# A change to a kernel

A Trainium2 kernel in Tile for eight cores. Each change is traced through the code before it is run; then its result is given, and at the end why.

## The inputs

From the reference program:

~~~python
D_MODEL = 1024
BATCH = 1
SEQ = 1024
DEPTH = 1
D_MIX = D_MODEL
M_HEADS = 4
M_DH = 96
M_W = M_HEADS * M_DH
M_CHUNK = 64
M_CONV = 4
A_HEADS = 6
A_KV = 2
A_DH = 64
A_W = A_HEADS * A_DH
A_KVW = A_KV * A_DH
WINDOW = 128
S_HEADS = 4
S_DH = 64
S_W = S_HEADS * S_DH
S_BLOCK = 128
EPS = 1e-6
SPLITS = (M_W, M_W, M_HEADS, M_HEADS, M_W,
          A_W, A_KVW, A_KVW, A_W,
          S_W, S_W, S_W, S_W)
N_IN = int(sum(SPLITS))
OFFSETS = tuple(int(o) for o in np.cumsum(SPLITS)[:-1])
kernel_name = "hymba_style_mlstm_swa_stickbreak"
_drawn_inputs = setup_float32
def setup_float32(seed: int = 0) -> dict:
    key = jax.random.key(0)
    ks = jax.random.split(key, 20)
    nrm = jax.random.normal
    f32 = jnp.float32
    d = D_MODEL
    return {
        "x": nrm(ks[0], (BATCH, SEQ, d), f32),
        "c": nrm(ks[1], (BATCH, d), f32),
        "w_mod": nrm(ks[2], (DEPTH, d, 3 * d), f32) * (0.5 * d ** -0.5),
        "b_mod": nrm(ks[3], (DEPTH, 3 * d), f32) * 0.02,
        "g_pre": 1.0 + 0.05 * nrm(ks[4], (DEPTH, d), f32),
        "g_post": 1.0 + 0.05 * nrm(ks[5], (DEPTH, d), f32),
        "w_in": nrm(ks[6], (DEPTH, d, N_IN), f32) * d ** -0.5,
        "m_conv_w": nrm(ks[7], (DEPTH, M_CONV, M_W), f32) * M_CONV ** -0.5,
        "m_conv_b": nrm(ks[8], (DEPTH, M_W), f32) * 0.02,
        "m_wq": nrm(ks[9], (DEPTH, M_HEADS, M_DH, M_DH), f32) * M_DH ** -0.5,
        "m_wk": nrm(ks[10], (DEPTH, M_HEADS, M_DH, M_DH), f32) * M_DH ** -0.5,
        "m_b_i": nrm(ks[11], (DEPTH, M_HEADS), f32) * 0.1,
        "m_b_f": 3.0 + 0.5 * nrm(ks[12], (DEPTH, M_HEADS), f32),
        "m_norm_g": 1.0 + 0.05 * nrm(ks[13], (DEPTH, M_W), f32),
        "m_skip": 1.0 + 0.05 * nrm(ks[14], (DEPTH, M_W), f32),
        "a_sinks": nrm(ks[15], (DEPTH, A_HEADS), f32) * 0.5,
        "w_out": nrm(ks[16], (DEPTH, D_MIX, d), f32) * D_MIX ** -0.5,
    }
def setup_float32(seed=0):
    import zlib
    import numpy as np
    out = dict(_drawn_inputs(seed))
    spreads = {}
    factors = {'g_post': 3.543,
     'm_conv_b': 7.75,
     'm_b_i': 200.0,
     'm_norm_g': 5.603,
     'm_skip': 8.0,
     'a_sinks': 140.601}
    for name, (base, spread) in spreads.items():
        noise = np.random.default_rng([zlib.crc32(name.encode()), seed]).standard_normal(out[name].shape)
        drawn = base * np.exp(spread * noise) if base else spread * noise
        out[name] = __import__('jax').numpy.asarray(drawn.astype(out[name].dtype))
    for name, factor in factors.items():
        out[name] = (out[name] * factor).astype(out[name].dtype)
    return out
def setup_inputs():
    return {k: jnp.asarray(v).astype(jnp.bfloat16) for k, v in setup_float32(0).items()}
~~~

## The kernel

This version passes the check below. Parts that the changes do not touch are left out, as marked.

~~~python
import numpy as np
import ml_dtypes
import concourse.bass as bass
from concourse import masks
from concourse import mybir
from concourse.libnrt import PhysicalAddress, logical_to_physical_core_id
from concourse.kernels.custom_comms.operand import get_peer_info
BF = mybir.dt.bfloat16
F32 = mybir.dt.float32
ALU = mybir.AluOpType
ACTF = mybir.ActivationFunctionType
AX = mybir.AxisListType
CORES = ("core_a", "core_b", "hbm")
GROUPS = [list(range(8))]
EPS = 1e-6
SLOPES = [2.0 ** (-8.0 * (n + 1) / 6.0) for n in range(6)]
O_MU, O_MV, O_MI, O_MZ = 0, 384, 768, 776
O_AQ, O_AK, O_AV, O_AZ = 1160, 1544, 1672, 1800
O_SQ, O_SK, O_SV, O_SZ = 2184, 2440, 2696, 2952
def input_shard_spec():
    return {
        "w_mod": (None, CORES, None),
        "c": (None, CORES),
    }
def _peer(arm, r):
    logical = arm.logical - arm.logical % 8 + r
    d = PhysicalAddress.from_phys(logical_to_physical_core_id(logical, arm.node_id_4), node_id=arm.node_id_4)
    mask = get_peer_info(arm.pa, d).peer_dma_mask
    return d, mask, bin(mask).count("1")
# ... lines 30 to 61 left out
def kernel(tc, ins, outs):
    nc = tc.nc
    V, A, P, T, SP = nc.vector, nc.scalar, nc.gpsimd, nc.tensor, nc.sync
# ... lines 65 to 70 left out
    with tc.sbuf_pool(name="sb", bufs=1) as sb, tc.psum_pool(name="ps", bufs=1) as pp:
        def tile(shape, dt, name, bufs=1, tag=None):
            return sb.tile(shape, dt, name=name, tag=tag or name, bufs=bufs)
        cnt = [0]
        def pst(shape, dt=F32, tag="mm", bufs=None):
            cnt[0] += 1
            return pp.tile(shape, dt, name=f"{tag}{cnt[0]}", tag=tag, bufs=bufs or {"mm": 2, "x": 5, "acc": 1}[tag])
        def after(b, a):
            b, a = getattr(b, "ins", b), getattr(a, "ins", a)
            tc.add_manual_dep(b, a.name, mybir.DependencyInfo(mybir.DependencyClass.NoSync, mybir.DependencyReason.DATA), reason="order")
            return b
        ms = tc.manual_schedule()
        ms.__enter__()
        zer = tile([128, 128], BF, "zer")
        zer5 = tile([128, 512], BF, "zer5")
        V.memset(zer5[:], 0.0)
        V.memset(zer[:], 0.0)
        xb2 = tile([128, 2, 1024], BF, "xb2")
        rowsA = tile([32, 128], BF, "rowsA")
        ident_ = tile([128, 128], BF, "ident_")
        ident = ident_[:]
        negones_ = tile([128, 128], BF, "negones_")
        negones = negones_[:]
        V.memset(negones, -1.0)
        rowsG = tile([8, 128], BF, "rowsG")
        r8 = lambda ap: ap.rearrange("o (j p) -> (o j) p", p=128)
        ccol = tile([128, 1], BF, "ccol")
        wm = tile([128, 3072], BF, "wm")
        wmv = ins["w_mod"][0]
        trin_ = tile([128, 128], BF, "trin_")
        trin = trin_[:]
        A.dma_start(out=ccol[:], in_=ins["c"].rearrange("o p -> p o"))
        A.dma_start(out=wm[:, 0:1024], in_=wmv[:, 0:1024])
        A.dma_start(out=wm[:, 1024:2048], in_=wmv[:, 1024:2048])
        A.preload_act_table_set("silu_and_others")
        P.dma_start(out=rowsA[8:32], in_=r8(ins["b_mod"]))
        P.dma_start(out=rowsA[0:8], in_=r8(ins["g_pre"]))
        masks.make_identity(nc, ident)
        rowsB = tile([28, 96], BF, "rowsB")
        P.dma_start(out=rowsB[0:16], in_=ins["m_conv_w"][0].rearrange("k (g c) -> (k g) c", c=96))
        P.dma_start(out=rowsB[16:20], in_=ins["m_conv_b"].rearrange("o (g c) -> (o g) c", c=96))
        P.dma_start(out=rowsB[20:24], in_=ins["m_norm_g"].rearrange("o (g c) -> (o g) c", c=96))
        P.dma_start(out=rowsB[24:28], in_=ins["m_skip"].rearrange("o (g c) -> (o g) c", c=96))
        P.dma_start(out=rowsG[:], in_=r8(ins["g_post"]))
        wi = ins["w_in"][0].rearrange("(k p) c -> p k c", p=128)
        bulk = []
        late = []
        def loads2():
            held = late[1:]
            late.clear()
            for args in held:
                bulk_dma(*args)
        def bulk_dma(o, i, depth=680000):
            if late:
                late.append((o, i, depth))
                return
            size = 2 if o.dtype == BF else 4
            for n_ in o.shape:
                size *= n_
            d = SP.dma_start(out=o, in_=i)
            ahead = 0
            for d0, s0 in reversed(bulk):
                if ahead >= depth:
                    tc.add_manual_dep(d.ins, d0.ins.name, mybir.DependencyInfo(mybir.DependencyClass.Sync, mybir.DependencyReason.DATA), reason="bulk depth")
                    break
                ahead += s0
            bulk.append((d, size))
        def xload(b, who):
            xv = ins["x"][0, bass.ds(who * 128, 128)].rearrange("(t h) d -> h t d", h=2)
            for hh in range(2):
                bulk_dma(xb2[64 * hh:64 * hh + 64, b], xv[hh])
        xload(1, pid)
        xload(0, prv)
        def wload(name, c0, n, parts=2):
            w = tile([128, 8, n], BF, name)
            st = 8 // parts
            for a in range(parts):
                bulk_dma(w[:, st * a:st * a + st], wi[:, st * a:st * a + st, c0:c0 + n])
            return w
        bif = tile([128, 2, 4], BF, "bif")
        wG = wload("wG", O_MI, 8, 1)
        wS = wload("wS", O_SQ, 512, 8)
        flg = tile([128, 1], F32, "flg")
        bulk_dma(flg[:], tabs["flg"][bass.ds(nz, 1)].rearrange("o p c -> (o p) c"))
        f8 = tile([8, 144], F32, "f8")
        bulk_dma(f8[:], tabs["f8"][:, :])
        ident8, stril8, ones8 = f8[:, 0:8], f8[:, 8:16], f8[:, 16:144]
        erow = f8[:, 16:144]
        perm = tile([128, 128], F32, "perm")
        bulk_dma(perm[:], tabs["perm"][:, :])
        wMu = wload("wMu", O_MU, 384, 4)
        wqk = tile([96, 2, 4, 96], BF, "wqk")
        bulk_dma(wqk[:, 0], ins["m_wq"][0].rearrange("g d e -> d g e"))
        bulk_dma(wqk[:, 1], ins["m_wk"][0].rearrange("g d e -> d g e"))
        wMv = wload("wMn", O_MV, 384, 4)
        relt = tile([128, 256], BF, "relt")
        bulk_dma(relt[:], tabs["relt"][bass.ds(nz, 1)].rearrange("o p c -> (o p) c"))
        snk = tile([128, 6], BF, "snk")
        bulk_dma(snk[:], ins["a_sinks"][0:1, :].partition_broadcast(128).rearrange("p o f -> p (o f)"))
        mmask = tile([128, 2, 128], BF, "mmask")
        bulk_dma(mmask[:], tabs["mmask"][bass.ds(h, 1)].rearrange("o p (b t) -> (o p) b t", b=2))
        wA = wload("wA", O_AQ, 640, 4)
        wSv = wload("wSv", O_SV, 256, 2)
        bulk_dma(wm[:, 2048:3072], wmv[:, 2048:3072])
        wZm = wload("wZm", O_MZ, 384, 4)
        wZs = wload("wZs", O_SZ, 256, 2)
        wZa = wload("wZa", O_AZ, 384, 4)
        smask = tile([128, 4, 128], BF, "smask")
        bulk_dma(smask[:], tabs["smask"][bass.ds(h, 1)].rearrange("o p (b t) -> (o p) b t", b=4))
        bulk_dma(trin, tabs["trin"][:, :])
        wo = ins["w_out"][0]
        wo_as = tile([128, 5, 1024], BF, "wo_as")
        wo_m = tile([96, 4, 1024], BF, "wo_m")
        wov = wo[384:1024].rearrange("(b p) d -> p b d", p=128)
        wov2 = wo[0:384].rearrange("(g p) d -> p g d", p=96)
        for b in range(5):
            bulk_dma(wo_as[:, b:b + 1], wov[:, b:b + 1], 200000)
        late.append(None)
        for gg in range(4):
            bulk_dma(wo_m[:, gg:gg + 1], wov2[:, gg:gg + 1], 200000)
        mhalf = tile([128, 4], F32, "mhalf")
        V.memset(mhalf[:], -0.5)
        gmod = tile([128, 8], F32, "gmod")
        epsc = tile([128, 1], F32, "epsc")
        V.memset(epsc[:], EPS)
        onesr = tile([128, 128], F32, "onesr")
        V.memset(onesr[:], 1.0)
        onesb = tile([128, 128], BF, "onesb")
        V.memset(onesb[:], 1.0)
        vMs = tile([128, 8, 97], BF, "vMs")
        V.memset(vMs[:, :, 96:97], 1.0)
        moda = tile([128, 8, 16], F32, "moda")
        gMs, gMr = [tile([128, 8, 2], F32, n) for n in ("gMs", "gMr")]
        qkMs, qkMr = [tile([96, 8, 192], BF, n) for n in ("qkMs", "qkMr")]
        vMr = tile([128, 8, 97], BF, "vMr")
        qkSs, qkSr = [tile([64, 8, 192], BF, n) for n in ("qkSs", "qkSr")]
        vSs, vSr = [tile([128, 8, 40], F32, n) for n in ("vSs", "vSr")]
        ymS, ymr = [tile([96, 8, 64], BF, n) for n in ("ymS", "ymr")]
        ysS, ysr = [tile([128, 8, 64], BF, n) for n in ("ysS", "ysr")]
        shared = [moda, gMr, qkMr, vMr, qkSr, vSr, ymr, ysr]
        cc_ctx = tc.collective(replica_groups=GROUPS, shared_outs=[s_[:] for s_ in shared], sems=8)
        cc = cc_ctx.__enter__()
        def coll(k, out_ap, in_ap, **pat):
            inc = cc.remote_dma_broadcast_einops(out_ap, in_ap, remote_sem=cc.sems[k], **pat)
            trig = cc.last_trigger
            cc.wait_inc(cc.sems[k], inc, acquire=[out_ap])
            return trig
        A2A = dict(rearrange="R p S f -> S p R f")
        S = {}
        def keep_warm(n, tag="acc"):
            if S.get("live") is not None:
                live = S["live"]
                for _ in range(n):
                    T.matmul(live, zer[:], zer5[:, 0:live.shape[1]], start=False, stop=False, skip_group_check=True)
                return
            warm = pst([128, 512], tag=tag)
            for _ in range(n):
                T.matmul(warm[:], zer[:], zer5[:], start=True, stop=True, skip_group_check=True)
        keep_warm(6)
        A.activation(ccol[:], ccol[:], ACTF.Silu)
        A.preload_act_table_set("natural_log_exp_and_others")
        tps = pst([128, 32], BF)
        T.transpose(tps[:], rowsA[:], ident[0:32, 0:32])
        colA = tile([128, 32], F32, "colA")
        V.tensor_copy(colA[:], tps[:])
        V.tensor_scalar(colA[:, 8:32], colA[:, 8:32], 0.125, None, ALU.mult)
        V.tensor_scalar(colA[:, 16:24], colA[:, 16:24], 0.125, None, ALU.add)
        mps = pst([128, 16])
        for j in range(16):
            T.matmul(mps[:, j:j + 1], wm[:, 128 * j:128 * (j + 1)], ccol[:], start=True, stop=True)
        junk = tile([128, 1024], BF, "junk")
        ssx = tile([128, 3], F32, "ssx")
        rx = tile([128, 2], F32, "rx")
        xn = tile([128, 2, 1024], BF, "xn")
        KD = 5
        xo = [pst([128, KD, 128], BF, tag="x"), pst([128, 8 - KD, 128], BF, tag="x")]
        tl = {1: [xo[k // KD][:, k % KD] for k in range(8)]}
        modm = tile([128, 16], F32, "modm")
        hT = tile([128, 8, 2, 128], BF, "hT")
        gs = tile([128, 8], F32, "gs")
        modf = tile([128, 16], F32, "modf")
        def norm1(b):
            if b == 0:
                A.activation(junk[:], xb2[:, b], ACTF.Square, accum_out=ssx[:, b:b + 1])
            else:
                A.activation(junk[:, 0:640], xb2[:, b, 0:640], ACTF.Square, accum_out=ssx[:, b:b + 1])
                V.scalar_tensor_tensor(junk[:, 640:1024], xb2[:, b, 640:1024], 1.0, xb2[:, b, 640:1024], ALU.mult, ALU.mult, accum_out=ssx[:, 2:3])
                V.tensor_tensor(ssx[:, b:b + 1], ssx[:, b:b + 1], ssx[:, 2:3], ALU.add)
            A.activation(rx[:, b:b + 1], ssx[:, b:b + 1], ACTF.Ln, bias=epsc[:], scale=1.0 / 1024)
            A.activation(rx[:, b:b + 1], rx[:, b:b + 1], ACTF.Exp, scale=-0.5)
        def norm2(b):
            V.tensor_scalar(xn[:, b], xb2[:, b], rx[:, b:b + 1], None, ALU.mult)
        def norm3(b, tiles):
            for k in range(8):
                T.transpose(tiles[k], xn[:, b, 128 * k:128 * (k + 1)], ident)
        def modulate(b, tiles, ks, act):
            for k in ks:
                if act:
                    A.activation(hT[:, k, b], tiles[k], ACTF.Identity, bias=modf[:, k:k + 1], scale=gs[:, k:k + 1])
                else:
                    V.tensor_scalar(hT[:, k, b], tiles[k], gs[:, k:k + 1], modf[:, k:k + 1], ALU.mult, ALU.add)
        V.tensor_tensor(modm[:], mps[:], colA[:, 8:24], ALU.add)
        norm1(1)
        tpb = pst([96, 28], BF)
        T.transpose(tpb[:], rowsB[:], ident[0:28, 0:28])
        tpg = pst([128, 8], BF)
        T.transpose(tpg[:], rowsG[:], ident[0:8, 0:8])
        keep_warm(2)
        cdiag = tile([96, 4, 4, 96], BF, "cdiag")
        def cdiags(gg):
            P.tensor_tensor(cdiag[:, gg], ident[0:96, 0:96].unsqueeze(1).to_broadcast([96, 4, 96]), cw[:, gg].unsqueeze(2).to_broadcast([96, 4, 96]), ALU.mult)
        coll(0, moda[:], modm[:], repeat="R p f -> S p R f")
        P.dma_start(out=bif[:, 0], in_=ins["m_b_i"][0:1, :].partition_broadcast(128).rearrange("p o f -> p (o f)"))
        P.dma_start(out=bif[:, 1], in_=ins["m_b_f"][0:1, :].partition_broadcast(128).rearrange("p o f -> p (o f)"))
        V.tensor_scalar(xn[:, 1], xb2[:, 1], rx[:, 1:2], None, ALU.mult)
        colB = tile([96, 28], F32, "colB")
        V.tensor_copy(colB[:], tpb[:])
        V.tensor_scalar(colB[:, 20:24], colB[:, 20:24], 0.5, None, ALU.mult)
        V.tensor_scalar(colB[:, 24:28], colB[:, 24:28], 0.25, None, ALU.mult)
        cw = colB[:, 0:16].rearrange("p (k g) -> p g k", k=4)
        colG = tile([128, 8], BF, "colG")
        V.tensor_copy(colG[:], tpg[:])
        norm3(1, tl[1])
        norm1(0)
        cdiags(0)
        keep_warm(5)
        V.tensor_reduce(modf[:], moda[:].rearrange("p r f -> p f r"), AX.X, ALU.add)
        V.tensor_tensor(gs[:], modf[:, 8:16], colA[:, 0:8], ALU.mult)
        modulate(1, tl[1], range(0, KD), False)
        modulate(1, tl[1], range(KD, 8), True)
        def proj(ps, lhs, rhs):
            for k in range(8):
                T.matmul(ps, lhs(k), rhs(k), start=(k == 0), stop=(k == 7))
# ... lines 304 to 307 left out
        def prev_t():
            xp = [pst([128, KD, 128], BF, tag="x"), pst([128, 8 - KD, 128], BF, tag="x")]
            tl[0] = [xp[k // KD][:, k % KD] for k in range(8)]
            norm3(0, tl[0])
        def g_proj():
            psg = pst([128, 8])
            proj(psg[:], own, lambda k: wG[:, k])
            gsrc = psg[:].rearrange("p (q g) -> p g q", q=2).unsqueeze(2).to_broadcast([128, 4, 2, 2])
            bsrc = bif[:].rearrange("p q g -> p g q").unsqueeze(2).to_broadcast([128, 4, 2, 2])
            V.tensor_tensor(gh(gMs[:]), gsrc, bsrc, ALU.add)
            coll(1, gMr[:], gMs[:], **A2A)
        def mv_proj():
            S["n"] = psn = pst([128, 384])
            proj(psn[:], own, lambda k: wMv[:, k])
        def mv_evict():
            A.copy(gh(vMs[:])[:, :, 0, 0:96], S["n"][:].rearrange("p (g w) -> p g w", g=4))
        def hu_own():
            V.tensor_copy(hU[:, :, :, 2:66], hT[:, :, 1].rearrange("p k (q t) -> p k q t", q=2))
        def prev_d():
            modulate(0, tl[0], range(0, KD), False)
        def prev_a():
            modulate(0, tl[0], range(KD, 8), True)
        def hu_halo():
            V.tensor_scalar(hU[:, :, :, 0:2], hT[:, :, 0].rearrange("p k (q t) -> p k q t", q=2)[:, :, :, 62:64], flg[:], None, ALU.mult)
        qkv = qkSs[:].rearrange("p (b e h) f -> p b e h f", e=2, h=2)
        def sq_proj():
            S["sq"] = psq_ = pst([128, 2, 128], tag="x")
            for b in range(2):
                proj(psq_[:, b], lambda k: wS[:, k, 128 * b:128 * b + 128], own)
        def sk_proj():
            S["sk"] = psk_ = pst([128, 2, 128], tag="x")
            for b in range(2):
                proj(psk_[:, b], lambda k: wS[:, k, 256 + 128 * b:256 + 128 * b + 128], own)
        def sq_evict():
            for e in range(2):
                rows = slice(64 * e, 64 * e + 64)
                A.copy(qkv[:, :, e, :, 128:192], S["sq"][rows].rearrange("p b (h t) -> p b h t", h=2))
        def sk_evict():
            for e in range(2):
                rows = slice(64 * e, 64 * e + 64)
                V.tensor_scalar(qkv[:, :, e, 0, 0:128], S["sk"][rows], 0.125, None, ALU.mult)
            V.tensor_copy(gh(qkSs[:])[:, :, 1, 0:128], gh(qkSs[:])[:, :, 0, 0:128])
            coll(4, qkSr[:], qkSs[:], **A2A)
        def sv_proj():
            S["sv"] = psv = pst([128, 256])
            proj(psv[:], own, lambda k: wSv[:, k])
        def sv_evict():
            A.copy(gh(vSs[:, :, 0:32].bitcast(BF)), S["sv"][:].rearrange("p (g w) -> p g w", g=4).unsqueeze(2).to_broadcast([128, 4, 2, 64]))
            coll(5, vSr[:], vSs[:], **A2A)
        def g_gate():
            gps = pst([128, 8])
            for j in range(8):
                T.matmul(gps[:, j:j + 1], wm[:, 2048 + 128 * j:2048 + 128 * (j + 1)], ccol[:], start=True, stop=True)
            V.tensor_tensor(vSs[:, :, 32:40], gps[:].unsqueeze(1).to_broadcast([128, 8, 8]), colA[:, 24:32].unsqueeze(1).to_broadcast([128, 8, 8]), ALU.add)
        NP = 4
        PW = 1024 // NP
        zts = [tile([128, 7, PW], BF, f"zt{q}", tag=("wS", "zt1", "zt2", "zt3")[q]) for q in range(NP)]
        yf = tile([8, 128], F32, "yf")
        yc = tile([8, 128], F32, "yc")
# ... lines 367 to 381 left out
        def gate0():
            S["g"] = gps = pst([8, 2, 128])
            for q in range(2):
                T.matmul(gps[:, q], gMr[:, :, q], perm[:], start=True, stop=True)
        def gate1():
            gps = S["g"]
            A.activation(yc[:], gps[:, 1], ACTF.Exp, scale=-1.0)
            A.activation(yc[:], yc[:], ACTF.Ln, bias=1.0)
            V.tensor_scalar(yf[:], gps[:, 1], -1.0, None, ALU.mult)
            V.tensor_copy(li[:], gps[:, 0])
            V.memset(msc[:, 0:1], 0.0)
        def gate2():
            V.scalar_tensor_tensor(nlf[:], yf[:], 40.0, yc[:], ALU.max, ALU.min)
            V.tensor_tensor_scan(nB[:], ones8, nlf[:], 0.0, ALU.mult, ALU.add)
            ops_ = pst([8, 1])
            T.matmul(ops_[:], stril8, nB[:, 127:128], start=True, stop=True)
            V.scalar_tensor_tensor(av_[:], nB[:], ops_[:], li[:], ALU.add, ALU.add)
            V.tensor_tensor_scan(Mg[:], ones8, av_[:], -1e30, ALU.mult, ALU.max)
            V.tensor_scalar(nBh[:], half_t(nB[:]), ops_[:], None, ALU.add)
        def gate3():
            mps1 = pst([1, 8])
            T.matmul(mps1[:], Mg[:, 127:128], ident8, start=True, stop=True)
            V.tensor_tensor_scan(msc[:, 1:9], ones8[0:1, 0:8], mps1[:], 0.0, ALU.mult, ALU.max)
        def gate4():
            mps2 = pst([8, 1])
            T.matmul(mps2[:], msc[:, 0:8], onesr[0:1, 0:1], start=True, stop=True)
            V.tensor_scalar(Mh[:], half_t(Mg[:]), mps2[:], None, ALU.max)
            V.tensor_tensor(mm_[:], Mh[:], nBh[:], ALU.subtract)
        def gate_b():
            V.tensor_tensor(blk[:], Mh[:].unsqueeze(1).to_broadcast([8, 8, 64]), ident8.unsqueeze(2).to_broadcast([8, 8, 64]), ALU.mult)
        def gate5():
            mrp = pst([128, 8, 64], tag="x")
            T.matmul(mrp[:].rearrange("p r t -> p (r t)"), erow[:, 0:128], blk[:].rearrange("p r t -> p (r t)"), start=True, stop=True)
            aps = pst([128, 16], tag="x")
            for q in range(2):
                T.matmul(aps[64 * q:64 * q + 64, 0:8], av_[:].rearrange("r (t q) -> r q t", q=2)[:, q], ident8, start=True, stop=True)
                T.matmul(aps[64 * q:64 * q + 64, 8:12], mm_[:], ident8.rearrange("k (i q) -> k q i", q=2)[:, q], start=True, stop=True)
            A.copy(Mrow[:].rearrange("p i t -> p (i t)"), mrp[:].rearrange("p r t -> p (r t)"))
            V.tensor_copy(acol[:], aps[:, 0:12])
            V.tensor_scalar(emn[:], acol[:, 8:12], -1.0, 40.0, ALU.mult, ALU.min)
        def gate6():
            for b in range(2):
                V.scalar_tensor_tensor(argd[:, b], Mrow[:], -1.0, mmask[:, b].unsqueeze(1).to_broadcast([128, 4, 128]), ALU.mult, ALU.add)
        uT = tile([96, 4, 3, 66], BF, "uT")
        cu = tile([96, 4, 128], BF, "cu")
        cue = tile([96, 4, 128], F32, "cue")
        U = {}
        def u_head(gg):
            if gg % 2 == 0:
                U[gg // 2] = pst([96, 2, 2, 66], tag="x")
            proj(U[gg // 2][:, gg % 2], lambda k: wMu[:, k, 96 * gg:96 * gg + 96], lambda k: hU[:, k])
        def u_evict(b):
            A.copy(uT[:, 2 * b:2 * b + 2, 0:2], U[b][:])
        def u_shift():
            V.tensor_copy(uT[:, :, 2, 0:65], uT[:, :, 0, 1:66])
        def conv(b):
            if b == 0:
                U["c"] = psc = pst([96, 4, 128])
                T.matmul(psc[:], rowsB[:], ident[0:28, 16:20].unsqueeze(2).to_broadcast([28, 4, 128]), start=True, stop=False, skip_group_check=True)
            psc = U["c"]
            for gg in (2 * b, 2 * b + 1):
                for kk in range(4):
                    o = 2 + (kk - 3) // 2
                    c = (kk + 1) % 2
                    T.matmul(psc[:, gg], cdiag[:, gg, kk], uT[:, gg, c:c + 2, o:o + 64], start=False, stop=(kk == 3), skip_group_check=True)
        def conv_act():
            A.activation(cue[:], U["c"][:], ACTF.Tanh, scale=0.5)
        def conv_fin():
            V.scalar_tensor_tensor(cu[:], cue[:], 1.0, U["c"][:], ALU.add, ALU.mult)
        def qk_mm():
            U["q"] = pst([96, 4, 128], tag="x")
            U["k"] = pst([96, 4, 128], tag="x")
            for gg in range(4):
                T.matmul(U["q"][:, gg], wqk[:, 0, gg], cu[:, gg], start=True, stop=True)
            for gg in range(4):
                T.matmul(U["k"][:, gg], wqk[:, 1, gg], cu[:, gg], start=True, stop=True)
        def qk_evict():
            A.activation(gh(qkMs[:])[:, :, :, 128:192], U["q"][:].rearrange("p g (h t) -> p g h t", h=2), ACTF.Identity, scale=float(0.5 * 96 ** -0.5))
        def qk_evict2():
            V.tensor_scalar(gh(qkMs[:])[:, :, 0, 0:128], U["k"][:], 0.5, None, ALU.mult)
            V.tensor_copy(gh(qkMs[:])[:, :, 1, 0:128], gh(qkMs[:])[:, :, 0, 0:128])
            coll(3, qkMr[:], qkMs[:], **A2A)
        LAY = (
# ... lines 465 to 470 left out
        OFF = {7: (0, 128), 6: (128, 128), 5: (256, 256), 4: (512, 256), 2: (768, 384), 3: (1152, 384), 1: (1536, 512), 0: (2048, 512)}
        WHERE = {}
# ... lines 473 to 479 left out
        X = {}
# ... lines 481 to 483 left out
        def st_z(b):
            X[b] = x_ = pst([128, 512], tag="x")
            if b == 0:
                T.matmul(x_[:], ident, smask[:].rearrange("p b t -> p (b t)"), start=True, stop=False, skip_group_check=True)
            for j, o, c, n in LAY[b]:
                T.matmul(x_[:, o:o + n], qkSr[:, j, 0:128], qkSr[:, c // 64:(c + n) // 64, 128:192], start=(b > 0 and o == 0), stop=False, skip_group_check=True)
                if b > 0 and c == 128 * (j // 2):
                    T.matmul(x_[:, o:o + 128], ident, smask[:, 1 - j % 2], start=False, stop=False, skip_group_check=True)
        def st_sp(b):
            A.activation(spb[:, 512 * b:512 * b + 512], X[b][:], ACTF.Softplus)
        def suffix_mm(j, lhs, rhs, c0):
            for b, o, c, n in WHERE[j]:
                lo = max(c, c0)
                if lo < c + n:
                    T.matmul(X[b][:, o + lo - c:o + n], lhs, rhs[:, lo - c0:c + n - c0], start=False, stop=False, skip_group_check=True)
# ... lines 499 to 520 left out
        def st_acc(gi):
            if gi == 0:
                V.tensor_tensor(p76[:], spt[7], spt[6], ALU.add)
            elif gi == 1:
                V.tensor_tensor(accs[:, 0, 256:512], spt[5], spt[4], ALU.add)
                V.tensor_tensor(accs[:, 0, 384:512], accs[:, 0, 384:512], p76[:], ALU.add)
            else:
                V.tensor_tensor(accs[:, 1, 128:512], spt[3], spt[2], ALU.add)
                V.tensor_tensor(accs[:, 1, 256:512], accs[:, 1, 256:512], accs[:, 0, 256:512], ALU.add)
        def st_a(b):
            A.activation(atb[:, 512 * b:512 * b + 512], X[b][:], ACTF.Exp)
        def st_v(gi):
            if gi == 0:
                S["av"] = pst([128, 512], tag="acc")
                S["live"] = S["av"][:]
            for j in ((7, 6, 5, 4), (3, 2), (1, 0))[gi]:
                T.matmul(S["av"][:, 128 * (j // 2):512], vS2[:, j].rearrange("p d c -> p (d c)"), att[j], start=(j == 7), stop=(j == 0), skip_group_check=True)
            if gi == 2:
                S["live"] = None
        def tab_sp():
            A.preload_act_table_set("softplus")
        def tab_exp():
            A.preload_act_table_set("exp_and_others")
        def vm_send():
            V.tensor_copy(gh(vMs[:])[:, :, 1, 0:96], gh(vMs[:])[:, :, 0, 0:96])
            coll(2, vMr[:], vMs[:], **A2A)
        def zt_clear(q):
            P.memset(zts[q][:], 0.0)
        def st_vdup():
            P.tensor_copy(vS2[:], vSr[:, :, 0:32].bitcast(BF).unsqueeze(2).to_broadcast([128, 8, 2, 64]))
        def st_out():
            A.activation(ysS[:].rearrange("p r t -> p (r t)"), S["av"][:], ACTF.Copy, scale=0.5)
            coll(7, ysr[:], ysS[:], **A2A)
# ... lines 554 to 559 left out
        def ml_d(j):
            S["D", j] = D = tile([128, 128], BF, f"D{j}")
            A.activation(D[:], argd[:, j % 2, j // 2], ACTF.Exp, bias=acol[:, j:j + 1])
        def ml_f(i):
            if i == 0:
                V.tensor_tensor(ec[:].rearrange("p (i b) -> p i b", b=2), acol[:, 0:6].rearrange("p (i b) -> p i b", b=2), Mrow[:, 1:4, 0:1].to_broadcast([128, 3, 2]), ALU.subtract)
                A.activation(ec[:], ec[:], ACTF.Exp)
            n = 384 - 128 * i
            S["F", i] = F = tile([128, n], F32, f"F{i}")
            A.activation(F[:], Mrow[:].rearrange("p i t -> p (i t)")[:, 512 - n:512], ACTF.Exp, bias=Mrow[:, i + 1, 0:1], scale=-1.0)
        def ml_p(j):
            i = j // 2
            c0 = 128 * i
            n = 512 - c0
            ps = pst([128, 512], tag="x")
            T.matmul(ps[:, 0:n], qkMr[:, j, 0:128], qkMr[:, c0 // 64:8, 128:192], start=True, stop=True)
            Pm[j] = tile([128, 512], BF, f"Pm{j}")
            V.tensor_tensor(Pm[j][:, c0:c0 + 128], ps[:, 0:128], S["D", j][:], ALU.mult)
            if n > 128:
                V.scalar_tensor_tensor(Pm[j][:, c0 + 128:512], ps[:, 128:n], ec[:, j:j + 1], S["F", i][:], ALU.mult, ALU.mult)
        def ml_num(i):
            if i == 0:
                S["num"] = pst([128, 4, 97], tag="acc")
                S["live"] = S["num"][:].rearrange("p i c -> p (i c)")
            num = S["num"]
            for j in range(2 * i + 2):
                T.matmul(num[:, i], Pm[j][:, 128 * i:128 * i + 128], vMr[:, j], start=(i == 0 and j == 0), stop=(j == 2 * i + 1), skip_group_check=True)
            if i == 3:
                S["live"] = None
        def ml_norm():
            num = S["num"]
            A.activation(jk2[:], num[:, :, 0:96], ACTF.Square)
            V.tensor_reduce(ssm[:], jk2[:], AX.X, ALU.add)
        def ml_norm2():
            num = S["num"]
            V.tensor_copy(dab[:], num[:, :, 96])
            V.scalar_tensor_tensor(dab[:], dab[:], -1.0, dab[:], ALU.mult, ALU.max)
            V.tensor_tensor(dab[:], dab[:], emn[:], ALU.max)
            V.tensor_tensor(dab[:], dab[:], dab[:], ALU.mult)
            V.tensor_scalar(dab[:], dab[:], EPS, None, ALU.mult)
        def ml_norm3():
            V.scalar_tensor_tensor(ssm[:], ssm[:], 1.0 / 96, dab[:], ALU.mult, ALU.add)
            P.tensor_tensor(ssm[:], ssm[:], mhalf[:, 0:4], ALU.pow)
        def ml_out():
            V.tensor_tensor(hn[:], S["num"][:, :, 0:96], ssm[:].unsqueeze(2).to_broadcast([128, 4, 96]), ALU.mult)
        def ml_out2():
            hps = pst([96, 4, 128], BF)
            for i in range(4):
                T.transpose(hps[:, i], hn[:, i], ident)
            V.tensor_copy(ymS[:].rearrange("p r t -> p (r t)"), hps[:].rearrange("p i t -> p (i t)"))
            coll(6, ymr[:], ymS[:], **A2A)
        qA = tile([128, 3, 128], BF, "qA")
        kA = tile([128, 2, 256], BF, "kA")
        avN = tile([128, 2, 128], BF, "avN")
        snf = tile([128, 6], F32, "snf")
        Sf = tile([128, 6, 256], F32, "Sf", tag="wMu")
        mx = tile([128, 6], F32, "mx")
        sbias = tile([128, 6, 256], F32, "sbias")
        ngm = tile([128, 6], F32, "ngm")
        es = tile([128, 6], F32, "es")
        Pa = tile([128, 6, 256], BF, "Pa")
        sums = tile([128, 6], F32, "sums")
        PT = tile([128, 6, 2, 128], BF, "PT", tag="wSv")
        ya = tile([128, 3, 128], BF, "ya")
        def sw_q():
            S["swq"] = psq = pst([128, 3, 128])
            for b in range(3):
                proj(psq[:, b], lambda k: wA[:, k, 128 * b:128 * b + 128], own)
        def sw_qe():
            A.activation(qA[:], S["swq"][:], ACTF.Identity, scale=0.125)
        def sw_k():
            S["swk"] = psk = pst([128, 256])
            proj(psk[:], lambda k: wA[:, k, 384:512], both)
        def sw_ke():
            for kv in range(2):
                V.tensor_copy(kA[64 * kv:64 * kv + 64, kv], S["swk"][64 * kv:64 * kv + 64])
            for kv in range(2):
                P.tensor_copy(kA[64 - 64 * kv:128 - 64 * kv, kv], kA[64 * kv:64 * kv + 64, kv])
        def sw_v():
            S["swv"] = psav = pst([128, 2, 128])
            for b in range(2):
                proj(psav[:, b], lambda k: hT[:, k, b], lambda k: wA[:, k, 512:640])
        def sw_ve():
            A.activation(avN[:], S["swv"][:], ACTF.Copy, scale=0.5)
        def sw_s(n):
            b, e = n // 2, n % 2
            ps = pst([128, 256], tag="x")
            rows = slice(64 * e, 64 * e + 64)
            T.matmul(ps[:], qA[rows, b], kA[rows, n // 3], start=True, stop=True)
            V.tensor_tensor_reduce(Sf[:, n], ps[:], sbias[:, n], 1.0, snf[:, n:n + 1], ALU.add, ALU.max, mx[:, n:n + 1])
        def sw_b(n):
            P.tensor_scalar(sbias[:, n], relt[:], float(-SLOPES[n]), None, ALU.mult)
        def sw_max0():
            V.tensor_copy(snf[:], snk[:])
        def sw_max2():
            V.tensor_scalar(ngm[:], mx[:], -1.0, None, ALU.mult)
            V.tensor_tensor(es[:], snf[:], mx[:], ALU.subtract)
        def sw_e(a):
            for n in range(3 * a, 3 * a + 3):
                A.activation(Pa[:, n], Sf[:, n], ACTF.Exp, bias=ngm[:, n:n + 1], accum_out=sums[:, n:n + 1])
            if a:
                A.activation(es[:], es[:], ACTF.Exp)
        def sw_n():
            V.tensor_tensor(sums[:], sums[:], es[:], ALU.add)
            V.reciprocal(sums[:], sums[:])
        def sw_t(b):
            S["tp", b] = tp = pst([128, 2, 2, 128], BF)
            for e in range(2):
                for kb in range(2):
                    T.transpose(tp[:, e, kb], Pa[:, 2 * b + e, 128 * kb:128 * kb + 128], ident)
        def sw_te(b):
            V.tensor_copy(PT[:, 2 * b:2 * b + 2], S["tp", b][:])
        yan = tile([128, 6, 64], BF, "yan")
        def sw_v2():
            psa = pst([128, 6, 64])
            for n in range(6):
                kv = n // 3
                for kb in range(2):
                    T.matmul(psa[:, n], PT[:, n, kb], avN[:, kb, 64 * kv:64 * kv + 64], start=(kb == 0), stop=(kb == 1))
            S["psa"] = psa
        def sw_y():
            V.tensor_tensor(yan[:], S["psa"][:], sums[:].unsqueeze(2).to_broadcast([128, 6, 64]), ALU.mult)
        def sw_o():
            S["ya"] = psb = pst([128, 3, 128], BF)
            for b in range(3):
                T.transpose(psb[:, b], yan[:, 2 * b:2 * b + 2].rearrange("p n d -> p (n d)"), ident)
        zM = tile([96, 4, 128], BF, "zM")
        zA = tile([128, 3, 128], BF, "zA")
        zS = tile([128, 2, 128], BF, "zS")
        skc = tile([96, 4, 128], BF, "skc")
        ymt = tile([96, 4, 128], F32, "ymt")
        ym = tile([96, 4, 128], BF, "ym")
        ys = tile([128, 2, 128], BF, "ys")
        def z_proj(name, shape, w, n, m, blocks=None):
            if name not in S:
                S[name] = pst(shape, tag="x")
            ps = S[name]
            for b in blocks or range(n):
                proj(ps[:, b], lambda k: w[:, k, m * b:m * b + m], own)
        def z_act(name, shape):
            S[name, "e"] = e = tile(shape, F32, name + "e")
            A.activation(e[:], S[name][:], ACTF.Tanh, scale=0.5)
        def z_fin(name, z):
            V.scalar_tensor_tensor(z[:], S[name, "e"][:], 1.0, S[name][:], ALU.add, ALU.mult)
        def sk_pre():
            P.tensor_tensor(skc[:], cu[:], colB[:, 24:28].unsqueeze(2).to_broadcast([96, 4, 128]), ALU.mult)
        def ya_fin():
            V.tensor_tensor(ya[:], S["ya"][:], zA[:], ALU.mult)
        def emn_exp():
            A.activation(emn[:], emn[:], ACTF.Exp)
        def ym_pre():
            for g in range(4):
                V.scalar_tensor_tensor(ymt[:, g], ymr[:, 2 * g:2 * g + 2].rearrange("p h t -> p (h t)"), colB[:, 20 + g:21 + g], skc[:, g], ALU.mult, ALU.add)
        def ym_fin():
            V.tensor_tensor(ym[:], ymt[:], zM[:], ALU.mult)
        def ys_fin():
            for e in range(2):
                rows = slice(64 * e, 64 * e + 64)
                yv = ysr[rows].rearrange("p (b e h) t -> p b e h t", e=2, h=2)[:, :, e]
                V.tensor_tensor(ys[rows].rearrange("p b (h t) -> p b h t", h=2), yv, zS[rows].rearrange("p b (h t) -> p b h t", h=2), ALU.mult)
        ggc = tile([128, 8], F32, "ggc")
        ggr = tile([128, 1024], F32, "ggr")
        ggd = tc.dram_tile([1024], F32, name="ggd")
        def gg_pre():
            V.tensor_reduce(gmod[:], vSr[:, :, 32:40].rearrange("p r f -> p f r"), AX.X, ALU.add)
            P.tensor_tensor(ggc[:], gmod[:], colG[:], ALU.mult)
        def gg_dma():
            SP.dma_start(out=ggd[:].rearrange("(j p) -> p j", p=128), in_=ggc[:])
            SP.dma_start(out=ggr[:], in_=ggd[:].unsqueeze(0).partition_broadcast(128).rearrange("p o f -> p (o f)"))
        fin = tile([128, 1024], BF, "fin")
        so = tile([128, 3], F32, "so")
        ro = tile([128, 1], F32, "ro")
        yg = tile([128, 1024], F32, "yg", tag="wm")
        first = [True, True]
        def o_alloc():
            S["po"] = [pst([128, 512], tag="x") for _ in range(2)]
        def out_mm(items, halves, last):
            po = S["po"]
            for half in halves:
                for n_, (l, r) in enumerate(items):
                    T.matmul(po[half][:], l, r[:, 512 * half:512 * half + 512], start=first[half], stop=(last and n_ == len(items) - 1), skip_group_check=True)
                    first[half] = False
        def o_m(halves=(0, 1), last=False):
            out_mm([(ym[:, gg], wo_m[:, gg]) for gg in range(4)], halves, last)
        def o_s(halves=(0, 1), last=False):
            out_mm([(ys[:, b], wo_as[:, 3 + b]) for b in range(2)], halves, last)
        def o_a(halves=(0, 1), last=False):
            out_mm([(ya[:, b], wo_as[:, b]) for b in range(3)], halves, last)
        def zM_proj(a):
            z_proj("zM", [96, 4, 128], wZm, 4, 96, (2 * a, 2 * a + 1))
        def zS_proj():
            z_proj("zS", [128, 2, 128], wZs, 2, 128)
        def zA_proj():
            z_proj("zA", [128, 3, 128], wZa, 3, 128)
        def zM_act():
            z_act("zM", [96, 4, 128])
        def zS_act():
            z_act("zS", [128, 2, 128])
        def zA_act():
            z_act("zA", [128, 3, 128])
        def zM_fin():
            z_fin("zM", zM)
        def zS_fin():
            z_fin("zS", zS)
        def zA_fin():
            z_fin("zA", zA)
        sq_proj()
        norm2(0)
        hu_own()
        g_proj()
        cdiags(1)
        prev_t()
        prev_d()
        prev_a()
        hu_halo()
        sk_proj()
        sq_evict()
        sk_evict()
        gate0()
        gate1()
        tab_exp()
        u_head(0)
        cdiags(3)
        u_head(1)
        cdiags(2)
        u_evict(0)
        gate2()
        u_head(2)
        gate3()
        u_head(3)
        u_evict(1)
        u_shift()
        keep_warm(1)
        sw_b(4)
        conv(0)
        sw_b(5)
        sw_b(2)
        gate4()
        gate_b()
        sw_b(0)
        sw_b(1)
        sw_b(3)
        conv(1)
        mv_proj()
        conv_act()
        mv_evict()
        conv_fin()
        qk_mm()
        qk_evict()
        qk_evict2()
        vm_send()
        gate5()
        gate6()
        sw_k()
        sw_ke()
        sw_max0()
        sw_q()
        sw_qe()
        ml_f(0)
        sw_s(2)
        emn_exp()
        ml_d(0)
        ml_d(1)
        sw_s(0)
        sw_s(1)
        zt_clear(1)
        zt_clear(0)
        zt_clear(3)
        g_gate()
        sv_proj()
        sw_s(4)
        sv_evict()
        sw_s(5)
        sw_s(3)
        zt_clear(2)
        ml_f(1)
        ml_d(2)
        ml_d(3)
        ml_p(0)
        sw_max2()
        ml_p(1)
        ml_d(4)
        sw_e(0)
        ml_p(2)
        ml_d(5)
        sw_v()
        sw_ve()
        ml_d(7)
        ml_f(2)
        ml_p(3)
        ml_d(6)
        zS_proj()
        sw_t(0)
        ml_num(0)
        gg_pre()
        gg_dma()
        loads2()
        zS_act()
        ml_p(5)
        sw_te(0)
        zA_proj()
        zA_act()
        ml_p(4)
        ml_num(1)
        sw_e(1)
        tab_sp()
        zA_fin()
        ml_p(6)
        ml_p(7)
        zS_fin()
        ml_num(2)
        ml_num(3)
        sw_n()
        sw_t(1)
        sw_te(1)
        ml_norm2()
        ml_norm()
        ml_norm3()
        st_vdup()
        sk_pre()
        st_z(0)
        st_sp(0)
        st_z(1)
        st_sp(1)
        st_z(2)
        st_z(3)
        st_sp(2)
        st_sp(3)
        st_z(4)
        st_sp(4)
        tab_exp()
        st_acc(0)
        st_acc(1)
        st_acc(2)
        st_t(0)
        st_t(1)
        st_a(0)
        st_t(2)
        st_a(1)
        st_a(2)
        st_t(3)
        ml_out()
        ml_out2()
        st_a(3)
        st_t(4)
        st_a(4)
        sw_t(2)
        sw_te(2)
        sw_v2()
        sw_y()
        st_v(0)
        zM_proj(0)
        sw_o()
        st_v(1)
        st_v(2)
        st_out()
        ya_fin()
        zM_proj(1)
        ym_pre()
        zM_act()
        zM_fin()
        ym_fin()
        ys_fin()
        o_alloc()
        o_a((0, 1))
        o_m()
        o_s((0,), True)
        po = S["po"]
        A.preload_act_table_set("natural_log_exp_and_others")
        o_s((1,), True)
        A.activation(junk[:, 0:512], po[0][:], ACTF.Square, scale=1.0 / 32, accum_out=so[:, 0:1])
        V.tensor_scalar(so[:, 2:3], so[:, 0:1], EPS, None, ALU.add)
        V.tensor_tensor(yg[:, 0:512], po[0][:], ggr[:, 0:512], ALU.mult)
        A.activation(junk[:, 512:1024], po[1][:], ACTF.Square, scale=1.0 / 32, accum_out=so[:, 1:2])
        A.activation(ro[:], so[:, 1:2], ACTF.Ln, bias=so[:, 2:3])
        A.activation(ro[:], ro[:], ACTF.Exp, scale=-0.5)
        V.tensor_tensor(yg[:, 512:1024], po[1][:], ggr[:, 512:1024], ALU.mult)
        for q in range(NP):
            cs = slice(PW * q, PW * q + PW)
            V.scalar_tensor_tensor(fin[:, cs], yg[:, cs], ro[:], xb2[:, 1, cs], ALU.mult, ALU.add)
        cc_ctx.__exit__(None, None, None)
        ms.__exit__(None, None, None)
        with tc.collective(replica_groups=GROUPS, shared_outs=[z_[:] for z_ in zts], sems=NP) as cf:
            for arm in tc.SwitchCoreId([mybir.EngineType.Pool], n=128):
                r = arm.logical % 8
                if r != 0:
                    d, mask, _ = _peer(arm, 0)
                    for q in range(NP):
                        cf.remote_dma(zts[q][:, r - 1], fin[:, PW * q:PW * q + PW], remote_sem=cf.sems[q], pid=d.pnc, routing_id=d.rid, dma_engine_mask=mask)
                else:
                    cf.wait_entry_barrier(synchronizes=[])
                    total = sum(_peer(arm, q)[2] for q in range(1, 8))
                    for q in range(NP):
                        cf.wait_inc(cf.sems[q], total, acquire=[zts[q][:]])
        ov = out[0].rearrange("(r t h) d -> h t r d", r=8, h=2)
        SP.dma_start(out=ov[0][:, 0], in_=fin[0:64])
        A.dma_start(out=ov[1][:, 0], in_=fin[64:128])
        for q in range(NP):
            cs = slice(PW * q, PW * q + PW)
            SP.dma_start(out=ov[0][:, 1:8, cs], in_=zts[q][0:64])
            A.dma_start(out=ov[1][:, 1:8, cs], in_=zts[q][64:128])
~~~

## The check

Each version is built for the chip and then run in the instruction-level simulator with its race detector on. The run must end, and the outputs must be finite and agree with the reference within bounds. A version can fail by a data race, a semaphore race, a deadlock, NaN or inf, wrong values, a read of memory that it has not written, or a refusal by the build. The simulator fills memory that was never written with NaN and refuses most reads of bytes that still belong to an earlier tile. Tile gives a tile its slot at its first write; tiles of one tag take their slots in the order in which the code first writes them, while other ready work may be reordered; a deadlock over slots is found when the kernel is built.

## Change 1, to the kernel above

~~~diff
--- before.py
+++ after.py
@@ -180,14 +180,16 @@
         bulk_dma(trin, tabs["trin"][:, :])
         wo = ins["w_out"][0]
         wo_as = tile([128, 5, 1024], BF, "wo_as")
-        wo_m = tile([96, 4, 1024], BF, "wo_m")
+        wo_m = tile([128, 3, 1024], BF, "wo_m")
         wov = wo[384:1024].rearrange("(b p) d -> p b d", p=128)
-        wov2 = wo[0:384].rearrange("(g p) d -> p g d", p=96)
+        wov2 = wo[0:288].rearrange("(g p) d -> p g d", p=96)
+        wov3 = wo[288:384].rearrange("(g p) d -> p g d", p=32)
         for b in range(5):
             bulk_dma(wo_as[:, b:b + 1], wov[:, b:b + 1], 200000)
         late.append(None)
-        for gg in range(4):
-            bulk_dma(wo_m[:, gg:gg + 1], wov2[:, gg:gg + 1], 200000)
+        for gg in range(3):
+            bulk_dma(wo_m[0:96, gg:gg + 1], wov2[:, gg:gg + 1], 200000)
+        bulk_dma(wo_m[96:128], wov3, 200000)
         mhalf = tile([128, 4], F32, "mhalf")
         V.memset(mhalf[:], -0.5)
         gmod = tile([128, 8], F32, "gmod")
@@ -683,12 +685,13 @@
             S["ya"] = psb = pst([128, 3, 128], BF)
             for b in range(3):
                 T.transpose(psb[:, b], yan[:, 2 * b:2 * b + 2].rearrange("p n d -> p (n d)"), ident)
-        zM = tile([96, 4, 128], BF, "zM")
+        zM = tile([128, 3, 128], BF, "zM")
+        wZp = tile([128, 8, 3, 128], BF, "wZp", tag="wS")
         zA = tile([128, 3, 128], BF, "zA")
         zS = tile([128, 2, 128], BF, "zS")
         skc = tile([96, 4, 128], BF, "skc")
-        ymt = tile([96, 4, 128], F32, "ymt")
-        ym = tile([96, 4, 128], BF, "ym")
+        ymt = tile([128, 3, 128], F32, "ymt")
+        ym = tile([128, 3, 128], BF, "ym")
         ys = tile([128, 2, 128], BF, "ys")
         def z_proj(name, shape, w, n, m, blocks=None):
             if name not in S:
@@ -708,8 +711,12 @@
         def emn_exp():
             A.activation(emn[:], emn[:], ACTF.Exp)
         def ym_pre():
-            for g in range(4):
-                V.scalar_tensor_tensor(ymt[:, g], ymr[:, 2 * g:2 * g + 2].rearrange("p h t -> p (h t)"), colB[:, 20 + g:21 + g], skc[:, g], ALU.mult, ALU.add)
+            yv = ymr[:].rearrange("p (g h) t -> p g (h t)", h=2)
+            for g in range(3):
+                V.scalar_tensor_tensor(ymt[0:96, g], yv[:, g], colB[:, 20 + g:21 + g], skc[:, g], ALU.mult, ALU.add)
+            for g in range(3):
+                rows = slice(32 * g, 32 * g + 32)
+                V.scalar_tensor_tensor(ymt[96:128, g], yv[rows, 3], colB[rows, 23:24], skc[rows, 3], ALU.mult, ALU.add)
         def ym_fin():
             V.tensor_tensor(ym[:], ymt[:], zM[:], ALU.mult)
         def ys_fin():
@@ -740,19 +747,22 @@
                     T.matmul(po[half][:], l, r[:, 512 * half:512 * half + 512], start=first[half], stop=(last and n_ == len(items) - 1), skip_group_check=True)
                     first[half] = False
         def o_m(halves=(0, 1), last=False):
-            out_mm([(ym[:, gg], wo_m[:, gg]) for gg in range(4)], halves, last)
+            out_mm([(ym[:, gg], wo_m[:, gg]) for gg in range(3)], halves, last)
         def o_s(halves=(0, 1), last=False):
             out_mm([(ys[:, b], wo_as[:, 3 + b]) for b in range(2)], halves, last)
         def o_a(halves=(0, 1), last=False):
             out_mm([(ya[:, b], wo_as[:, b]) for b in range(3)], halves, last)
+        def zM_pack():
+            P.tensor_copy(wZp[:, :, :, 0:96], wZm[:, :, 0:288].rearrange("p k (g c) -> p k g c", g=3))
+            P.tensor_copy(wZp[:, :, :, 96:128], wZm[:, :, 288:384].rearrange("p k (g c) -> p k g c", g=3))
         def zM_proj(a):
-            z_proj("zM", [96, 4, 128], wZm, 4, 96, (2 * a, 2 * a + 1))
+            z_proj("zM", [128, 3, 128], wZp[:].rearrange("p k g c -> p k (g c)"), 3, 128, ((0,), (1, 2))[a])
         def zS_proj():
             z_proj("zS", [128, 2, 128], wZs, 2, 128)
         def zA_proj():
             z_proj("zA", [128, 3, 128], wZa, 3, 128)
         def zM_act():
-            z_act("zM", [96, 4, 128])
+            z_act("zM", [128, 3, 128])
         def zS_act():
             z_act("zS", [128, 2, 128])
         def zA_act():
@@ -789,12 +799,11 @@
         u_head(3)
         u_evict(1)
         u_shift()
-        keep_warm(1)
         sw_b(4)
+        sw_b(2)
+        gate4()
         conv(0)
         sw_b(5)
-        sw_b(2)
-        gate4()
         gate_b()
         sw_b(0)
         sw_b(1)
@@ -809,22 +818,21 @@
         qk_evict2()
         vm_send()
         gate5()
+        sw_max0()
         gate6()
         sw_k()
         sw_ke()
-        sw_max0()
         sw_q()
         sw_qe()
         ml_f(0)
+        zt_clear(3)
         sw_s(2)
         emn_exp()
         ml_d(0)
         ml_d(1)
         sw_s(0)
         sw_s(1)
-        zt_clear(1)
         zt_clear(0)
-        zt_clear(3)
         g_gate()
         sv_proj()
         sw_s(4)
@@ -833,6 +841,7 @@
         sw_s(3)
         zt_clear(2)
         ml_f(1)
+        zt_clear(1)
         ml_d(2)
         ml_d(3)
         ml_p(0)
@@ -843,7 +852,6 @@
         ml_p(2)
         ml_d(5)
         sw_v()
-        sw_ve()
         ml_d(7)
         ml_f(2)
         ml_p(3)
@@ -853,11 +861,13 @@
         ml_num(0)
         gg_pre()
         gg_dma()
+        zM_pack()
         loads2()
         zS_act()
         ml_p(5)
         sw_te(0)
         zA_proj()
+        sw_ve()
         zA_act()
         ml_p(4)
         ml_num(1)
@@ -873,9 +883,9 @@
         sw_t(1)
         sw_te(1)
         ml_norm2()
+        st_vdup()
         ml_norm()
         ml_norm3()
-        st_vdup()
         sk_pre()
         st_z(0)
         st_sp(0)
@@ -918,8 +928,8 @@
         ym_pre()
         zM_act()
         zM_fin()
+        ys_fin()
         ym_fin()
-        ys_fin()
         o_alloc()
         o_a((0, 1))
         o_m()
~~~

### Trace

1. The diff, hunk by hunk.
- Loads: `wo_m` goes from [96, 4, 1024] to [128, 3, 1024]; views `wov2` (rows 0–287) and `wov3` (rows 288–383) feed three loads and one load into partitions 96–127.
- Tiles: `zM`, `ymt`, `ym` become [128, 3, 128]; new `wZp` is [128, 8, 3, 128] BF with `tag="wS"`.
- `ym_pre`: three 96-row ops and three 32-row ops into partitions 96–127.
- `o_m`, `zM_proj`, `zM_act`: three blocks instead of four; `zM_proj` reads `wZp`.
- New `zM_pack`: two GpSimd copies from `wZm` into `wZp`.
- Order: `keep_warm(1)` removed; `sw_b(2)` and `gate4` before `conv(0)`; `sw_max0`, `zt_clear(3)`, `zt_clear(1)`, `sw_ve`, `st_vdup` and `ys_fin` moved; `zM_pack()` called after `gg_dma()`.

2. Loads. For gg = 0..2 partition p of `wo_m[0:96, gg]` receives row 96·gg + p. `wov3` is [32, 3, 1024] with "(g p) d -> p g d", so partition 96 + p, block g receives row 288 + 32g + p. All 128 × 3 × 1024 elements have a writer. `late` holds `None` and four entries; `held = late[1:]` issues all four at `loads2()`, before `o_m` is written. Closed.

3. Do `ym` and `wZp` use the same packing? `zM_pack` puts `wZm` column 96g + c at `wZp[..., g, c]` and column 288 + 32g + c at `wZp[..., g, 96 + c]`. `ym_pre` puts head 3, rows 32g..32g+31, into `ymt[96:128, g]`. Weight row 96 + p of block g is 288 + 32g + p. The three agree, so the contraction sums the same 384 products.

4. Operands of the 32-row ops. For g = 0, 1, 2 the inputs `yv[rows, 3]` and `skc[rows, 3]` and the scalar `colB[rows, 23:24]` all start at partition 32g; the output starts at 96. The Trainium skill's VectorE page warns about two SBUF inputs starting in different quadrants; here both start in the same one, for example 64 and 64 on the last trip. `ymr` and `skc` have 96 rows and g = 2 ends at row 95. In bounds.

5. PSUM for the z projection: [128, 3, 128] F32 is 1536 bytes, within a 2 KiB bank. `((0,), (1, 2))[a]` gives block 0 first and blocks 1 and 2 next; all three are filled before `zM_act`. The lhs slice `w[:, k, 128*b:128*b+128]` is 128 columns of the flattened 384. Closed by the shapes.

6. The slots of tag "mm" (bufs 2) after the moves. `gate3` takes `mps1`, `gate4` takes `mps2`, `conv(0)` takes `psc`, `mv_proj` takes `psn`. `psc` follows `mps1`, whose reader is the scan in `gate3`; `psn` follows `mps2`, whose readers are the `Mh` op in `gate4`. Neither depends on `psc` or `psn`. For `sw_ve`, `psav` stays live while `sw_t(0)` holds the other slot; `zA_proj` uses tag "x", and the next "mm" tile is in `sw_t(1)`, written after both `sw_te(0)` and `sw_ve`. No cycle here.

7. The slots of tag "wS". `def tile(shape, dt, name, bufs=1, tag=None)` gives one slot per tag unless told otherwise. Three tiles now share it:
- `wS = wload("wS", O_SQ, 512, 8)`, [128, 8, 512] BF, 8192 bytes per partition;
- `zts[0]`, from `tag=("wS", "zt1", "zt2", "zt3")[q]` with q = 0, [128, 7, 256] BF, 3584 bytes;
- `wZp`, 6144 bytes.
The maximum stays 8192 bytes, so the new tile costs no space. The question is the lifetimes.

8. Order of first writes. `wS` is written by its load at the start; its last readers are the matmuls in `sq_proj` and `sk_proj`. `zts[0]` is first written by `zt_clear(0)`, `P.memset(zts[q][:], 0.0)`, called after `sw_s(1)`. `wZp` is first written by `zM_pack()`, called after `gg_dma()`, later than `zt_clear(0)` in the code. The hand-over is therefore `wS`, then `zts[0]`, then `wZp`. The position of the `tile()` calls does not alter this.

9. Can `zts[0]` give up the slot before `wZp` needs it? A tile is released after all its accessors. The accessors of `zts[0]` are the memset, the final collective (`shared_outs=[z_[:] for z_ in zts]`, `cf.wait_inc(cf.sems[q], total, acquire=[zts[q][:]])`) and the output reads `SP.dma_start(out=ov[0][:, 1:8, cs], in_=zts[q][0:64])` with its `A` twin, for q = 0. The last are the kernel's final lines. So `zts[0]` holds the slot until the output has been read out.

10. What those last accessors need: beside the `wait_inc`, in the same `tc.SwitchCoreId`, `remote_dma` sends `fin`; `fin` is written from `yg` and `ro`; both come from `po`; `po` accumulates `ym` in `o_m`; `ym_fin` multiplies by `zM`; `zM_fin` reads `S["zM"]`; `zM_proj` reads `wZp`; `zM_pack` writes `wZp`. That write must have the "wS" slot, which waits for the release of `zts[0]`, which waits for the output DMAs. The chain closes on itself. Step 7's free space is thus the wrong comfort: the size fits, the lifetime does not.

11. Could other ordering break the cycle? Tiles of one tag are first written in code order, and `zt_clear(0)` stands before `zM_pack`, so `wZp` cannot go ahead of `zts[0]`. Before the change the tag had only `wS` and `zts[0]`, and `zts[0]` was its final holder, with no later tile to wait. The parts left out contain nothing the chain rests on; `st_t` and the tables are partly unseen and not relied on.

12. Remaining moves. `keep_warm(1)` wrote only a scratch bank that nothing reads. `st_vdup` before `ml_norm3` makes the GpSimd power wait for `vSr`, which `gg_pre` already needed. `sw_max0`, `ys_fin` and the `zt_clear` moves keep their data dependencies. `ymt`, `ym`, `zM` and `wo_m` shrink per partition. None yields another fault.

13. Weighing: packing, operands and PSUM hold. The single finding, the slot cycle of steps 8–10, is in the dependency graph on every schedule and is met while slots are assigned, before any data moves. The build should therefore report a deadlock over tag "wS", with `wZp` waiting on `zts[0]`.

Verdict before the run: it deadlocks (chance of passing: 3 in 100).

### Result

The version deadlocked.

~~~text
concourse.bass_interp.DeadlockException: Deadlock detected!
Tile wZp_451 (needed by I-851, InstTensorCopy from kernel.py::756) is waiting for a slot of tag 'wS' of pool 'sb' (bufs=1); all of that tag's slots are held by zt0_403.
If the tiles on a line above must be live at the same time, raise bufs= for their tag or give some of them another tag.
Core 0, ins I-852, InstTensorCopy from kernel.py::757 deadlocked waiting for instruction I-851, InstTensorCopy from kernel.py::756 to start in instruction I-852
Core 0, ins I-944, InstTensorCopy from kernel.py::552 deadlocked waiting for instruction I-852, InstTensorCopy from kernel.py::757 to start in instruction I-944
Core 0, ins I-948, InstTensorTensor from kernel.py::604 deadlocked waiting for instruction I-944, InstTensorCopy from kernel.py::552 to start in instruction I-948
Core 0, ins I-949, InstTensorTensor from kernel.py::708 deadlocked waiting for instruction I-948, InstTensorTensor from kernel.py::604 to start in instruction I-949
Core 0, ins I-1002, InstTensorTensor from kernel.py::606 deadlocked waiting for instruction I-948, InstTensorTensor from kernel.py::604 to complete in instruction I-1002
Core 0, ins I-1004, InstMatmult from kernel.py::610 deadlocked waiting for instruction I-1002, InstTensorTensor from kernel.py::606 to complete in instruction I-1004
Core 0, ins I-1005, InstMatmult from kernel.py::610 deadlocked waiting for instruction I-1002, InstTensorTensor from kernel.py::606 to complete in instruction I-1005
Core 0, ins I-1005, InstMatmult from kernel.py::610 deadlocked waiting for instruction I-1004, InstMatmult from kernel.py::610 to start in instruction I-1005
Core 0, ins I-1006, InstMatmult from kernel.py::610 deadlocked waiting for
~~~

## Trying a fix

Steps 8 to 10 found this: `wZp_451`, needed by I-851 at line 756, waits for slot 'wS' held by `zt0_403`. The repair must reverse the hand-over, so `zt_clear(0)` moves behind `zM_proj(1)`, the last reader of `wZp`; a separate tag would cost 6144 bytes per partition.

~~~diff
--- before.py
+++ after.py
@@ -833,5 +833,4 @@
         sw_s(0)
         sw_s(1)
-        zt_clear(0)
         g_gate()
         sv_proj()
@@ -926,4 +925,5 @@
         ya_fin()
         zM_proj(1)
+        zt_clear(0)
         ym_pre()
         zM_act()
~~~

The first writes now run `wS`, `wZp`, `zts[0]`. The memset waits only for the matmuls of `zM_proj(1)`, which need no later GpSimd work, and it still precedes the final collective. The slot stays at 8192 bytes, so space is unchanged. The remaining risk is a fault in the packed projection or its 32-row operands that the deadlock hid; steps 2 to 6 hold, which makes it small. Chance of passing: 88 in 100.

The patched version passed the check.

The run confirms that the slot order now closes and that packing and 32-row operands give right values in the simulator; the patched version was not run on a chip. The patch cures the fault and gives up only the early clearing of `zts[0]`. "The repair must reverse the hand-over" is too strong: on printed lines `wZp` could likely take tag "wA", whose 10240-byte tile is last read in `sw_v`.

## Why change 1 failed

The deciding rule, from the check's text, is that a tile gets its slot at its first write and tiles of one tag are first written in code order; with one slot, an earlier holder must be released without needing the later tile. Before the change `zts[0]` was the last tile of "wS" in the printed code, so holding the slot to the end kept nobody waiting.

On a chip. The build stops while the instructions are being ordered, so no program exists and nothing reaches a chip.

The trace in hindsight. Steps 8 to 10 decided it, and they hold. The failing run also shows `st_vdup`, the power in `ml_norm3` and `sk_pre` queued on GpSimd behind `zM_pack`, a pile-up that step 10 did not list. The pass of the patched version settles, for the simulator, the doubts of steps 2 to 6 and 12 together, since it keeps the packing, the 32-row operands and all the moves, and places only `zt_clear(0)` later. It tests none of them alone.

To carry over. When a change puts a new tile on an existing tag with one slot, list every tile of that tag in the order of first writes and check that no access of an earlier tile depends on a later one, the new tile included on either side; a size that fits says nothing about this.
